# A change to a kernel

A Trainium2 kernel in Tile. Each change is traced through the code before it is run; then its result is given, and at the end why.

## The inputs

From the reference program:

~~~python
D_MODEL = 1024
BATCH = 1
SEQ = 1024
DEPTH = 1
DEC_BATCH = 1
DEC_SEQ = 256
PAST_LEN = 128
N_FGROUPS = 4
FGROUP_DIM = 64
F_WIDTH = N_FGROUPS * FGROUP_DIM
N_HEADS = 6
QK_NOPE_DIM = 128
QK_ROPE_DIM = 64
V_HEAD_DIM = 128
QK_HEAD_DIM = QK_NOPE_DIM + QK_ROPE_DIM
Q_LORA_RANK = 384
KV_LORA_RANK = 256
ATTN_WIDTH = N_HEADS * V_HEAD_DIM
MIX_WIDTH = F_WIDTH + ATTN_WIDTH
IN_WIDTH = F_WIDTH + Q_LORA_RANK + KV_LORA_RANK + QK_ROPE_DIM
D_FF = ((8 * D_MODEL // 3 + 255) // 256) * 256
ROPE_THETA = 10000.0
EPS = 1e-6
Q_BLOCK = 128
SM_SCALE = 1.0 / math.sqrt(QK_HEAD_DIM)
kernel_name = "fnet_mla_parallel_encoder"
_drawn_inputs = setup_inputs
def setup_inputs(seed: int = 0) -> dict:
    key = jax.random.key(seed)
    ks = jax.random.split(key, 16)
    f32 = jnp.float32
    def w(k, shape, fan_in):
        return jax.random.normal(k, shape, f32) * (fan_in ** -0.5)
    def gain(k, shape):
        return 1.0 + 0.02 * jax.random.normal(k, shape, f32)
    return {
        "x_prompt": jax.random.normal(ks[0], (BATCH, SEQ, D_MODEL), f32),
        "x_sample": jax.random.normal(ks[1], (DEC_BATCH, DEC_SEQ, D_MODEL), f32),
        "norm_mix_g": gain(ks[2], (DEPTH, D_MODEL)),
        "w_in": w(ks[3], (DEPTH, D_MODEL, IN_WIDTH), D_MODEL),
        "q_norm_g": gain(ks[4], (DEPTH, Q_LORA_RANK)),
        "w_q_up": w(ks[5], (DEPTH, Q_LORA_RANK, N_HEADS * QK_HEAD_DIM), Q_LORA_RANK),
        "kv_norm_g": gain(ks[6], (DEPTH, KV_LORA_RANK)),
        "w_kv_up": w(ks[7], (DEPTH, KV_LORA_RANK, N_HEADS * (QK_NOPE_DIM + V_HEAD_DIM)), KV_LORA_RANK),
        "w_out": w(ks[8], (DEPTH, MIX_WIDTH, D_MODEL), MIX_WIDTH),
        "norm_ffn_g": gain(ks[9], (DEPTH, D_MODEL)),
        "w_gate": w(ks[10], (DEPTH, D_MODEL, D_FF), D_MODEL),
        "w_up": w(ks[11], (DEPTH, D_MODEL, D_FF), D_MODEL),
        "w_down": w(ks[12], (DEPTH, D_FF, D_MODEL), D_FF),
        "final_norm_g": gain(ks[13], (D_MODEL,)),
    }
def setup_inputs(seed=0):
    import zlib
    import numpy as np
    out = dict(_drawn_inputs(seed))
    spreads = {}
    factors = {'norm_mix_g': 6.766,
     'q_norm_g': 8.0,
     'kv_norm_g': 8.0,
     'norm_ffn_g': 4.049,
     'final_norm_g': 2.742}
    for name, (base, spread) in spreads.items():
        noise = np.random.default_rng([zlib.crc32(name.encode()), seed]).standard_normal(out[name].shape)
        drawn = base * np.exp(spread * noise) if base else spread * noise
        out[name] = __import__('jax').numpy.asarray(drawn.astype(out[name].dtype))
    for name, factor in factors.items():
        out[name] = (out[name] * factor).astype(out[name].dtype)
    return out
~~~

## The kernel

This version passes the check below. Parts that the changes do not touch are left out, as marked.

~~~python
import math
from contextlib import ExitStack
import concourse.bass as bass
import concourse.tile as tile
from concourse import mybir
from concourse._compat import with_exitstack
from concourse.masks import make_identity
F32 = mybir.dt.float32
F32R = mybir.dt.float32r
AF = mybir.ActivationFunctionType
ALU = mybir.AluOpType
AX = mybir.AxisListType
P = 128
D = 1024
T = 1280
S0, S1 = 1024, 256
TC = [(0, 512), (512, 512), (1024, 256)]
KD = D // P
FW, QR, KVR, RD, VD = 256, 384, 256, 64, 128
H = 6
KQ, KKV = QR // P, KVR // P
# ... lines 22 to 25 left out
def f(ap):
    return ap.bitcast(F32)
@with_exitstack
def encoder_kernel(ctx, tc, A, out):
# ... lines 30 to 33 left out
                mybir.EngineType.PE,
                mybir.EngineType.Activation,
                mybir.EngineType.DVE,
                mybir.EngineType.Pool,
            }
        )
    )
# ... lines 41 to 47 stand in the diff
        return f"{s}_{uid[0]}"
    def wtile(shape, dt, s="w"):
        return sb.tile(shape, dt, tag="w", bufs=n_w, name=nm(s))
    def vtile(shape, dt, s="v"):
        return sb.tile(shape, dt, tag="s", bufs=n_s, name=nm(s))
    def pair(n, s):
        if n <= 256:
            t = vtile([P, 2, n], F32R, s)
            return (t[:, 0, :], t[:, 1, :])
        return (vtile([P, n], F32R, s), vtile([P, n], F32R, s))
# ... lines 58 to 64 stand in the diff
        return vtile(shape, F32, "araw")
    def bank(n=512, s="mm"):
        return ps.tile([P, n], F32, tag="mm", bufs=4, name=nm(s))
    def big(s="sc"):
        flip[0] ^= 1
        return ps.tile([P, 1024], F32, tag=f"sc{flip[0]}", bufs=1, name=nm(s))
    def act_copy(o, i, scale=None):
        if scale is None:
            nc.scalar.activation(o, i, AF.Copy)
        else:
            nc.scalar.activation(o, i, AF.Copy, scale=scale)
    def sub_lo(eng, o, i, hi):
        eng.tensor_tensor(o, i, f(hi), op=ALU.subtract)
# ... lines 78 to 86 stand in the diff
                nc.tensor.matmul(o[:, c], L[a], R[b][:, c], start=first and i == 0 and j == 0, stop=end, skip_group_check=again)
    nc.scalar.preload_act_table_set("natural_log_exp_and_others")
    ident = sb.tile([P, P], F32, name="ident")
    make_identity(nc, ident)
    ones_r = sb.tile([P, P], F32R, name="ones_r")
    nc.vector.memset(f(ones_r), 1.0)
    eps = sb.tile([P, 1], F32, name="eps")
    nc.vector.memset(eps, EPS)
    gains = sb.tile([P, 31], F32, name="gains")
    nc.scalar.dma_start(gains, A["gains"])
    g_mix, g_q, g_kv, g_ffn, g_fin = (
        gains[:, 0:8], gains[:, 8:11], gains[:, 11:13], gains[:, 13:21], gains[:, 21:29],
    )
    alt = sb.tile([P, 2], F32R, name="alt")
    act_copy(alt, gains[:, 29:31])
    rope_cs = vtile([P, 8, 2, 32], F32, "rope_cs")
    dft = pair(256, "dft")
    rcol = sb.tile([P, 10], F32, name="rcol")
    krst, krt, krw = {}, {}, {}
    def wload(src, n):
        r = wraw(n)
        nc.sync.dma_start(r, src)
        return r
    def wsplit(r, n):
        t = wtile([P, 2, n], F32R, "whl")
        act_copy(t[:, 0, :], r)
        sub_lo(nc.gpsimd, t[:, 1, :], r, t[:, 0, :])
        return t
    class Weights:
        def __init__(self, specs):
            self.specs, self.raw, self.hl, self.nl, self.ns, self.end = specs, {}, {}, 0, 0, len(specs)
        def load(self, upto):
            while self.nl < min(upto, self.end):
                src, n = self.specs[self.nl]
                self.raw[self.nl] = wload(src, n)
                self.nl += 1
        def split(self, upto, ahead=2):
            while self.ns < min(upto, len(self.specs)):
                self.load(self.ns + 1)
                self.hl[self.ns] = wsplit(self.raw.pop(self.ns), self.specs[self.ns][1])
                self.ns += 1
                self.load(self.ns + ahead)
        def get(self, i):
            assert i in self.hl, i
            return self.hl[i]
    class Rstd:
        def __init__(self, acc, n, dim):
            self.acc, self.n, self.dim = acc, n, dim
        def pre(self):
# ... lines 136 to 150 stand in the diff
            nc.scalar.activation(r0, a, AF.Exp, scale=-0.5)
            self.t = (b, a, r0)
        def post_op(self, i):
            n = self.n
            b, a, r0 = self.t
            if i == 0:
                self.v = vtile([P, n], F32, "var")
                nc.vector.tensor_scalar(self.v, b[:, :n], 1.0 / self.dim, EPS, op0=ALU.mult, op1=ALU.add)
            elif i == 1:
                nc.vector.tensor_tensor(a, r0, r0, op=ALU.mult)
            elif i == 2:
                nc.vector.scalar_tensor_tensor(a, a, -0.5, self.v, op0=ALU.mult, op1=ALU.mult)
            else:
                self.r = vtile([P, n], F32, "rstd")
                nc.vector.scalar_tensor_tensor(self.r, a, 1.5, r0, op0=ALU.add, op1=ALU.mult)
        def post(self):
            for i in range(4):
                self.post_op(i)
            return self.r
    WA, WB, wa2, wb2, wr = [None] * KD, [None] * KD, [None], [None], {}
    X, xr, xacc = {}, {}, {}
    def load_w(k):
        wr[k] = wraw(960)
        for c0, c1 in ((0, 512), (512, 960)) if k == 0 else ((0, 960),):
            nc.sync.dma_start(wr[k][:, c0:c1], A["w_in"][k * P : (k + 1) * P, c0:c1])
            if c0 == 0 and k < 2:
                load_x(0, k)
    def split_w(k, part):
        if part == 0:
            if k % 2 == 0:
                wa2[0] = wtile([P, 2, 2, 512], F32R, "wA")
            t = WA[k] = wa2[0][:, k % 2]
            r = wr[k][:, 0:512]
        else:
            if k % 2 == 0:
                wb2[0] = wtile([P, 2, 2, 448], F32R, "wB")
# ... lines 187 to 189 left out
        act_copy(t[:, 0, :], r, scale=g)
        nc.vector.scalar_tensor_tensor(t[:, 1, :], r, g, f(t[:, 0, :]), op0=ALU.mult, op1=ALU.subtract)
    def load_x(t, k):
        t0, n = TC[t]
        xr[t, k] = araw([P, n])
        nc.sync.dma_start(xr[t, k], A["x"][k * P : (k + 1) * P, t0 : t0 + n])
    def split_x(t, k, eng):
        n = TC[t][1]
        r = xr.pop((t, k))
        x = pair(n, "x")
# ... lines 200 to 214 left out
    rb, aout, raws, cacc, CN, U = {}, {}, {}, {}, {}, {}
# ... lines 216 to 231 left out
        rb[t] = xch[t].post()
# ... lines 233 to 265 left out
    def proj_U(t, j):
        b = bank()
        for k in range(KD):
            w = WB[k]
            L = sl(X[t, k], j * P, (j + 1) * P)
            mm3(b[:, :320], L, (w[:, 0, 128:448], w[:, 1, 128:448]), k == 0, k == KD - 1)
        ub[t, j] = b
    def evac_U(t, j):
# ... lines 274 to 287 left out
        src = b[:, 256:320].rearrange("p (a b) -> p a b", a=2)
        nc.vector.tensor_scalar(krw[t][:, j], src, r, None, op0=ALU.mult)
    def rope_k(t):
# ... lines 291 to 294 left out
        ca, sa = tmp([P, nj, 2, 32]), tmp([P, nj, 2, 32])
# ... lines 296 to 306 left out
    def fold_U(q, eng):
        a, b, c, d = (UQ[i] for i in range(4))
        if q == 0:
            for n, (x, y, op) in enumerate(
                ((a, d, ALU.add), (b, c, ALU.add), (a, d, ALU.subtract), (c, b, ALU.subtract))
            ):
                FU[n] = vtile([P, 512], F32, "fu")
                eng.tensor_tensor(FU[n], x, y, op=op)
            return
        i, op = (q - 1) // 2 * 2, ALU.add if q % 2 else ALU.subtract
        x, y = (a, c) if i == 0 else (b, d)
        e = vtile([P, 512], F32, "eu")
        eng.tensor_tensor(e, FU[i], FU[i + 1], op=op)
        eng.tensor_tensor(e[0:1, 0:256], x[0:1, 0:256], y[0:1, 0:256], op=op)
        if q % 2:
            eu2[0] = wtile([P, 2, 2, 512], F32R, "E")
        t = eu2[0][:, (q - 1) % 2]
        o = EU[q - 1] = (t[:, 0, :], t[:, 1, :])
        eng.tensor_copy(o[0], e)
        sub_lo(eng, o[1], e, o[0])
    def rcols(t):
        t0, n = TC[t]
        b = bank()
        nj = n // P
        for j in range(nj):
            nc.tensor.transpose(b[:, 32 * j : 32 * j + 32], rb[t][0:32, j * P : (j + 1) * P], ident[0:32, 0:32])
# ... lines 333 to 335 left out
    wkv = [(A["wkv"][:, 1024 * p : 1024 * (p + 1)], 1024) for p in range(3)]
    wspec = wkv[:1]
    ikv = [0]
    iq = len(wspec)
    wspec += [(A["wq"][:, 768 * i : min(768 * (i + 1), 3456)], min(768, 3456 - 768 * i)) for i in range(5)]
    ib = len(wspec)
    wspec += [(A["basis"][n * P : (n + 1) * P, :], 1024) for n in range(2)] + [(A["basis_s"], 512)]
# ... lines 343 to 349 stand in the diff
    W.end = idn
    def kr_transpose(t):
        t0, n = TC[t]
        b = bank()
        for j in range(n // P):
            src = krt[t][:, j].rearrange("p a c -> p (a c)")
            nc.tensor.transpose(b[:, j * P : (j + 1) * P], src, ident)
        krst[t] = vtile([P, n], F32R, "krst")
        act_copy(krst[t][0:64, :], b[0:64, :n])
        h = tmp([P, n], F32R)
        act_copy(h[64:128, :], b[64:128, :n])
        nc.vector.tensor_tensor(krst[t][64:128, :], b[64:128, :n], f(h[64:128, :]), op=ALU.subtract)
    def late_consts():
        nc.sync.dma_start(rope_cs.rearrange("p a b c -> p (a b c)"), A["rope"])
        d = tmp([P, 256])
        nc.sync.dma_start(d, A["dft"])
        act_copy(dft[0], d)
# ... lines 367 to 369 left out
    dummy = vtile([P, 512], F32R, "dummy")
    nc.vector.memset(f(dummy), 1.0)
    warm = bank()
    for i in range(9):
        nc.tensor.matmul(warm, ones_r, dummy, start=i == 0, stop=i == 8)
# ... lines 375 to 475 left out
    def q_rope(r, t):
        t0, n = TC[t]
        c0 = t0 if t < 2 else 0
        b = bank()
        for k in range(KQ):
            mm3(b[:, :n], wq_piece(r, (k * P, (k + 1) * P)), CN[t, k], k == 0, k == KQ - 1)
        s = vtile([P, n], F32, "qs")
        nc.vector.tensor_tensor(s, b[:, :n], rope_c[:, c0 : c0 + n], op=ALU.mult)
        w = vtile([P, n], F32, "qw")
        for lo, hi in ((slice(0, 64), slice(64, 128)), (slice(64, 128), slice(0, 64))):
            nc.vector.tensor_tensor(w[lo, :], b[hi, :n], rope_s[hi, c0 : c0 + n], op=ALU.mult)
        nc.gpsimd.tensor_tensor(s, s, w, op=ALU.add)
        nc.sync.dma_start(qd[r, t, 1], s)
    def q_nope(t, h):
        t0, n = TC[t]
        b = bank()
        for k in range(KQ):
            mm3(b[:, :n], wq_piece(3 + h, (k * P, (k + 1) * P)), CN[t, k], k == 0, k == KQ - 1)
        s = tmp([P, n])
        act_copy(s, b[:, :n])
        nc.scalar.dma_start(qd[h, t, 0], s)
    mixd = {}
    for c in range(8):
        for t, (t0, n) in enumerate(TC):
            mixd[c, t] = dr.tile([P, n], F32, name=f"mix{c}_{t}")
    def store_mix(c, t, s):
        nc.gpsimd.dma_start(mixd[c, t], s)
    def channel_dft(c, half, lo_hl, hi_hl, tl):
        Dc, Ds = sl(dft, 0, 128), sl(dft, 128, 256)
        s = bank()
        if half == 512:
            ab = big()
# ... lines 508 to 515 stand in the diff
        y = [tmp([P, half]) for _ in range(2)]
        act_copy(y[0][:, 0:1], a[:, 0:1])
        act_copy(y[1][:, 0:1], s[:, 0:1])
        def put(i, o, k0, k1, step):
            ks = slice(k0, k1, step)
            n = abs(k1 - k0)
            op = ALU.add if i else ALU.subtract
            nc.vector.tensor_tensor(y[i][:, o : o + n], a[:, ks], bs[:, ks], op=op)
        if len(tl) == 2:
            put(0, 1, 1, 257, 1)
            put(0, 257, 511, 256, -1)
            put(1, 1, 511, 255, -1)
            put(1, 257, 1, 256, 1)
            for i, t in enumerate(tl):
                store_mix(c, t, y[i])
        else:
            put(0, 1, 1, half, 1)
            put(1, 1, half - 1, 0, -1)
            for i in range(2):
                fresh.append((mixd[c, tl[0]][:, i * half : (i + 1) * half], y[i]))
    rd = {(h, t): dr.tile([1, TC[t][1]], F32, name=f"rs{h}_{t}") for h in range(H) for t in range(3)}
# ... lines 537 to 544 left out
    def kproj(h, t, now=True):
        t0, n = TC[t]
        w = W.get(ikv[h // 2])
# ... lines 548 to 555 left out
    def vproj(hp, t, j, now=True):
# ... lines 557 to 559 left out
        for kk in range(KKV):
            L = sl(CN[t, KQ + kk], j * P, (j + 1) * P)
            o = 512 + kk * 256
            mm3(b[:, :256], L, (w[:, 0, o : o + 256], w[:, 1, o : o + 256]), kk == 0, kk == KKV - 1)
        for a in range(2):
# ... lines 565 to 567 left out
            v, src = sl(Vt[h, t], j * P, (j + 1) * P), b[:, a * P : (a + 1) * P]
# ... lines 569 to 603 left out
    class Block:
# ... lines 605 to 638 left out
        def exp(self, i):
            b, w = self.sc.pop(i)
            if i == 0:
                self.sums = sb.tile([P, 4, 2], F32, tag="sm", bufs=4, name=nm("sm"))
            sm = self.sums[:, i, :]
            self.done += 1
            if not self.moved:
                if i % 2 == 0:
                    make = wtile if w > 256 else vtile
# ... lines 648 to 652 left out
                self.parts = [wtile([P, 2, 8, 4, 32], F32, "P") for _ in range(2)]
            src = b.rearrange("p (k c j) -> p k c j", c=4, j=32)
# ... lines 655 to 659 left out
        def inverse(self):
            r = sb.tile([P, 4], F32, tag="rs", bufs=4, name=nm("rs"))
            q = self.nq
            if self.moved:
                nc.vector.tensor_tensor(r[:, :q], self.sums[:, :q, 0], self.sums[:, :q, 1], op=ALU.add)
                nc.vector.reciprocal(r[:, :q], r[:, :q])
            else:
                nc.vector.reciprocal(r[:, :q], self.sums[:, :q, 0])
            nc.sync.dma_start(rd[self.h, self.t].rearrange("o (q p) -> p (o q)", p=P), r[:, :q])
        def spread(self):
            self.r = vtile([P, self.n], F32, "r")
            nc.sync.dma_start(self.r, rd[self.h, self.t].broadcast_to([P, self.n]))
        def move(self, a):
            if a % 2 == 0:
                self.Y.append(wtile([P, 2, 8, 4, 32], F32, "Y"))
            for c in range(4):
                nc.sync.dma_start(
                    self.Y[a // 2][32 * c : 32 * c + 32, a % 2], self.parts[c // 2][32 * a : 32 * a + 32, c % 2]
                )
        def squares(self, kp):
            o = wraw(1024)
            for a in range(2):
                src = self.Y[a][:, :, 2 * kp : 2 * kp + 2].rearrange("p a k q i -> p (k q) a i")
                dst = o.rearrange("p (k a i) -> p k a i", a=4, i=32)[:, :, 2 * a : 2 * a + 2, :]
                nc.vector.transpose(dst, src)
            return o[:, 0:512], o[:, 512:1024]
        def trans(self, kc):
            b = bank()
            for j in range(self.nq):
                nc.tensor.transpose(b[:, j * P : (j + 1) * P], self.P[j][:, kc * P : (kc + 1) * P], ident)
            return b[:, : self.n]
        def pv(self, kc, pt):
            if self.acc is None:
# ... lines 693 to 699 stand in the diff
                if (self.h, self.t) in KEPT:
                    o = MX[2 + self.h, self.t] = pair(self.n, "mx")
                    act_copy(o[0], s)
                    sub_lo(nc.vector, o[1], s, o[0])
                else:
                    fresh.append((mixd[2 + self.h, self.t], s))
    blocks = [Block(h, t) for h in range(H) for t in range(3)]
    S = [(n, i) for n, b in enumerate(blocks) for i in range(b.nq)]
    V = [(b, kp) for b in blocks for kp in range(b.nk // 2)]
    extra = {}
    first = {}
    for s, (n, i) in enumerate(S):
        first.setdefault(n, s)
    def at(s, fn):
        extra.setdefault(s, []).append(fn)
    for n, b in enumerate(blocks):
        if n + 1 < len(blocks):
            nx = blocks[n + 1]
            at(max(first[n] - QL, 0), lambda nx=nx: qload(nx.h, nx.t))
            for i in range(2):
                at(first[n + 1] - 2 - QS + i, lambda nx=nx, i=i: qsplit(nx.h, nx.t, i))
        if b.t == 1 and b.h % 2 == 0 and b.h + 2 < H:
            at(first[n], lambda h=b.h: W.load(ikv[h // 2 + 1] + 1))
            at(first[n] + 6, lambda h=b.h: W.split(ikv[h // 2 + 1] + 1, 0))
        if b.t == 1:
            h = b.h + 1
            if h < H:
                fl = [lambda h=h, t=t: kproj(h, t, False) for t in range(3)]
                if h % 2 == 0:
                    fl += [lambda h=h, t=t, j=j: vproj(h // 2, t, j, False) for t in range(3) for j in range(TC[t][1] // P)]
                for k, fn in enumerate(fl):
                    at(first[n] + k * 6 // len(fl), fn)
# ... lines 732 to 744 left out
        for _ in range(min(k, len(moves))):
            b, a = moves.pop(0)
            b.move(a)
    def step(cur, more=()):
        nonlocal pend, prev, turned, count
        new, turned, pop, room = list(turned), [], None, 1
        count += 1
        full, last = False, None
        heads, short[:] = short[:], []
        while V and room > 0:
# ... lines 755 to 757 left out
            if b.moved and b.ready is not None and count >= b.ready:
                pop = V.pop(0)
# ... lines 760 to 771 left out
        for pt, (b, kc, src) in zip(pts, new):
# ... lines 773 to 776 left out
        for pt, (b, kc, src) in zip(pts, new):
# ... lines 778 to 781 left out
        if prev is not None:
            last = blocks[prev[0]]
# ... lines 784 to 789 left out
        for b, kc, pt in pend:
# ... lines 791 to 864 left out
    R, Rh = [], {}
    for c in range(2):
        r = big()
        for j in range(2):
            w = W.get(ib + j)
            for q in range(4):
                qs = slice(q * 256, (q + 1) * 256)
                L = sl(EU[q], j * 256 + c * P, j * 256 + (c + 1) * P)
# ... lines 873 to 882 left out
        for hf in range(2):
            Rh[c, hf] = pair(512, "R")
            src = r[:, hf * 512 : (hf + 1) * 512].rearrange("p (a k) -> p a k", a=2)
# ... lines 886 to 892 left out
    for c in range(2):
        for n in range(2):
            L = sl(U[n], c * P, (c + 1) * P)
# ... lines 896 to 912 left out
    Ha, Hb, HV, hacc, HN = {}, {}, {}, {}, {}
    hd = [dr.tile([P, 1024], F32, name=f"hd{m}") for m in range(8)]
    hd2 = dr.tile([P, 8, 256], F32, name="hd2")
    def hview(m, t):
        if (m, t) in HV:
            return HV[m, t]
        if t < 2:
            return Ha[m // 2][:, m % 2, t * 512 : (t + 1) * 512]
        return Hb[0][:, m, :]
    def square_sum(acc, m, t):
        n = TC[t][1]
        if m == 0:
            acc[t] = vtile([P, n], F32, "hacc")
            nc.scalar.activation(acc[t], hview(m, t), AF.Square)
        else:
            q = tmp([P, n])
            nc.scalar.activation(q, hview(m, t), AF.Square)
            nc.gpsimd.tensor_tensor(acc[t], acc[t], q, op=ALU.add)
    xres = {}
    def load_res(m, t):
        t0, n = TC[t]
        xres[m, t] = araw([P, n])
        nc.sync.dma_start(xres[m, t], A["x"][m * P : (m + 1) * P, t0 : t0 + n])
    def out_proj(w, m, t):
        n = TC[t][1]
        b = bank()
        for c in range(8):
            mm3(b[:, :n], (w[:, 0, c * P : (c + 1) * P], w[:, 1, c * P : (c + 1) * P]), MX[c, t], c == 0, c == 7)
        if t == 0 and m % 2 == 0:
            Ha[m // 2] = wtile([P, 2, 1024], F32, "h")
        elif t == 2 and m == 0:
            Hb[0] = wtile([P, 8, 256], F32, "hb")
        nc.vector.tensor_tensor(hview(m, t), b[:, :n], xres.pop((m, t)), op=ALU.add)
        square_sum(hacc, m, t)
        if t == 1:
# ... lines 948 to 979 stand in the diff
        load_res(m + 1, 0) if m < 7 else load_res(0, 1)
        out_proj(W.get(io + m), m, 0)
        step(None)
        mload(m, 1) if m < 7 else None
        mload(m, 2) if m < 7 else None
        if m:
            msplit(m - 1, 1, nc.vector)
            msplit(m - 1, 2, nc.vector)
# ... lines 988 to 1024 stand in the diff
        if q < 2 * NB and q not in raws2:
            src = A["w_up" if q % 2 else "w_gate"]
            raws2[q] = [wload(src[f_ * P : (f_ + 1) * P, :], 1024) for f_ in (q // 2 * 2, q // 2 * 2 + 1)]
    def prep(upto):
        while done[0] < min(upto, len(seq)):
            n = done[0]
            fp, k, name = seq[n]
# ... lines 1032 to 1074 stand in the diff
        gate = state[fp, 0]
        fa, fb = 2 * fp, 2 * fp + 1
        add = lambda o, x, y: nc.vector.tensor_tensor(o, x, y, op=ALU.add)
        def finish(key, dst):
            if k == 0:
                nc.scalar.activation(st[key], st[key], AF.Silu)
            else:
                put(dst, st[key], gate[key])
        if name == "A11":
# ... lines 1084 to 1104 stand in the diff
        elif name == "S3":
            block_product(st["Y"], L, B["T3"], True, True)
            add(st["22"], st["22"], st["Y"])
            finish("22", ad[fb, 1])
        elif name == "S4":
            block_product(st["Z"], L, B["B22"], False, True)
            add(st["12"], st["21"], st["Z"])
            finish("12", ad[fa, 1])
        elif name == "A22":
# ... lines 1114 to 1145 stand in the diff
            for t in range(2):
                araws[f_, t] = araw([P, 512])
                nc.sync.dma_start(araws[f_, t], ad[f_, t])
        araws[2 * fp, 2] = araw([P, 512])
        nc.sync.dma_start(araws[2 * fp, 2], ad2[fp])
    def split_a(fp, t):
        for f_ in (2 * fp, 2 * fp + 1)[: 2 if t < 2 else 1]:
            o = split(pair(512, "at"), araws.pop((f_, t)), nc.vector)
            if t < 2:
                AT[f_, t] = o
            else:
                AT[f_, 2], AT[f_ + 1, 2] = sl(o, 0, 256), sl(o, 256, 512)
    def down(fps, m, t):
        o = bank()[:, : TC[t][1]]
        fs = [f_ for fp in fps for f_ in (2 * fp, 2 * fp + 1)]
# ... lines 1161 to 1190 stand in the diff
        k = len(ms)
        o = vtile([P, k, n], F32, "o")
        for i, m in enumerate(ms):
            g = g_fin[:, m : m + 1]
            if on_pool:
                nc.gpsimd.tensor_tensor(o[:, i], hg[t, m], fch[t].r, op=ALU.mult)
            else:
                nc.vector.scalar_tensor_tensor(o[:, i], hview(m, t), g, fch[t].r, op0=ALU.mult, op1=ALU.mult)
        nc.sync.dma_start(out[ms[0] * P : (ms[-1] + 1) * P, t0 : t0 + n].rearrange("(k p) n -> p k n", p=P), o)
    def scale_h(t, m):
        hg[t, m] = vtile([P, TC[t][1]], F32, "hg")
        act_copy(hg[t, m], hview(m, t), scale=g_fin[:, m : m + 1])
# ... lines 1203 to 1246 stand in the diff
    out_norm(2, (2, 3))
    out_norm(2, (4,))
    out_norm(2, (7,), True)
def _order():
    import numpy as np
    a = np.arange(256)
    b = np.concatenate([[256], np.arange(511, 256, -1)])
    return np.concatenate([a, b, a + 512, b + 512])
def _layout(inputs):
# ... lines 1256 to 1272 left out
    w_out = g("w_out")[0].reshape(8, 128, 8, 128).transpose(2, 1, 0, 3).reshape(1024, 1024)
# ... lines 1274 to 1295 left out
    c1, s1 = cs[:, 0].T, cs[:, 1].T
# ... lines 1297 to 1306 left out
def kernel(**inputs):
# ... lines 1308 to 1312 left out
    A = {
# ... lines 1314 to 1324 left out
~~~

## The check

Each version is built for the chip and then run in the instruction-level simulator with its race detector on. The run must end, and the outputs must be finite and agree with the reference within bounds. A version can fail by a data race, a semaphore race, a deadlock, NaN or inf, wrong values, a read of memory that it has not written, or a refusal by the build. The simulator fills memory that was never written with NaN and refuses most reads of bytes that still belong to an earlier tile. Tile gives a tile its slot at its first write; tiles of one tag take their slots in the order in which the code first writes them, while other ready work may be reordered; a deadlock over slots is found when the kernel is built.

## Change 1, to the kernel above

~~~diff
--- before.py
+++ after.py
@@ -41,7 +41,7 @@
     sb = ctx.enter_context(tc.tile_pool(name="sb", bufs=1))
     ps = ctx.enter_context(tc.tile_pool(name="ps", bufs=1, space=bass.MemoryType.PSUM))
     dr = ctx.enter_context(tc.tile_pool(name="dr", bufs=1, space=bass.MemoryType.DRAM))
-    n_w, n_s = 9, 61
+    n_w, n_s = 9, 60
     uid, flip = [0], [0]
     def nm(s):
         uid[0] += 1
@@ -58,7 +58,7 @@
     def sl(hl, a, b):
         return (hl[0][:, a:b], hl[1][:, a:b])
     def tmp(shape, dt=F32, s="tmp"):
-        return sb.tile(shape, dt, tag="tmp", bufs=4, name=nm(s))
+        return sb.tile(shape, dt, tag="tmp", bufs=5, name=nm(s))
     def wraw(n):
         return sb.tile([P, n], F32, tag="wraw", bufs=4, name=nm("wraw"))
     def araw(shape):
@@ -78,9 +78,9 @@
     def split_ps(hl, src):
         act_copy(hl[0], src)
         sub_lo(nc.vector, hl[1], src, hl[0])
-    def mm3(o, L, R, first, last, again=False):
+    def mm3(o, L, R, first, last, again=False, whole=False):
         n = o.shape[-1]
-        parts = [slice(0, 256), slice(256, 512)] if n == 512 else [slice(0, n)]
+        parts = [slice(0, 256), slice(256, 512)] if n == 512 and not whole else [slice(0, n)]
         for i, (a, b) in enumerate(((0, 0), (0, 1), (1, 0))):
             for j, c in enumerate(parts):
                 end = last and i == 2 and j == len(parts) - 1
@@ -136,15 +136,19 @@
             self.hl = pair(self.n, "ssq")
             act_copy(self.hl[0], self.acc)
             sub_lo(nc.vector, self.hl[1], self.acc, self.hl[0])
-        def mid(self):
+        def sum(self, b):
             n = self.n
-            b = bank()
             if isinstance(self.acc, list):
                 for i, q in enumerate(self.acc):
                     nc.tensor.matmul(b[:, :n], f(ones_r), q, start=i == 0, stop=i == len(self.acc) - 1)
             else:
                 nc.tensor.matmul(b[:, :n], ones_r, self.hl[0], start=True, stop=False)
                 nc.tensor.matmul(b[:, :n], ones_r, self.hl[1], start=False, stop=True)
+        def mid(self, b=None):
+            n = self.n
+            if b is None:
+                b = bank()
+                self.sum(b)
             a = vtile([P, n], F32, "ln")
             nc.scalar.activation(a, b[:, :n], AF.Ln, bias=eps, scale=1.0 / self.dim)
             r0 = vtile([P, n], F32, "r0")
@@ -343,7 +347,7 @@
     ikv += [len(wspec), len(wspec) + 1]
     wspec += wkv[1:]
     io = len(wspec)
-    wspec += [(A["w_out"][m * P : (m + 1) * P, :], 1024) for m in range(8)] * 3
+    wspec += [(A["w_out"][m * P : (m + 1) * P, :], 1024) for m in range(8)] * 2
     idn = len(wspec)
     wspec += [(A["w_down"][ff * P : (ff + 1) * P, :], 1024) for ff in range(NF)]
     W = Weights(wspec)
@@ -508,8 +512,8 @@
             a, b = ab[:, 0:512], ab[:, 512:1024]
         else:
             a, b = bank(), bank()
-        mm3(a[:, :half], Dc, lo_hl, True, True)
-        mm3(b[:, :half], Ds, hi_hl, True, True)
+        mm3(a[:, :half], Dc, lo_hl, True, True, whole=True)
+        mm3(b[:, :half], Ds, hi_hl, True, True, whole=True)
         mm3(s[:, 0:2], Dc, sl(hi_hl, 0, 2), True, True)
         bs = tmp([P, half])
         act_copy(bs, b[:, :half])
@@ -693,7 +697,7 @@
                 self.acc = bank()
             kt, j = (kc // 4, kc % 4) if self.t < 2 else (2, kc)
             v = Vt[self.h, kt]
-            mm3(self.acc[:, : self.n], sl(v, j * P, (j + 1) * P), pt, kc == 0, kc == self.nk - 1)
+            mm3(self.acc[:, : self.n], sl(v, j * P, (j + 1) * P), pt, kc == 0, kc == self.nk - 1, whole=True)
             if kc == self.nk - 1:
                 s = tmp([P, self.n])
                 nc.vector.tensor_tensor(s, self.acc[:, : self.n], self.r, op=ALU.mult)
@@ -948,32 +952,31 @@
             nc.sync.dma_start(hd[m], Ha[m // 2][:, m % 2, :])
         elif t == 2 and m == 7:
             nc.sync.dma_start(hd2, Hb[0])
-    hch, C0 = {}, {}
-    def scaled(m, t, make):
-        c = make([P, TC[t][1]], F32, "c")
+    hch = {}
+    def scaled(o, m, t):
         g = g_ffn[:, m : m + 1]
-        nc.vector.scalar_tensor_tensor(c, hview(m, t), g, hch[t].r, op0=ALU.mult, op1=ALU.mult)
-        return c
+        nc.vector.scalar_tensor_tensor(o, hview(m, t), g, hch[t].r, op0=ALU.mult, op1=ALU.mult)
     def split(o, c, eng):
         act_copy(o[0], c)
         sub_lo(eng, o[1], c, o[0])
         return o
     B = {k: [None] * 4 for k in ("B11", "B21", "B22", "T1", "T2", "T3", "T4")}
-    tt = {}
-    def combos(j):
-        ca, cb = scaled(j, 1, vtile), scaled(j + 4, 1, vtile)
-        s1, s2, s3, s4 = (vtile([P, 512], F32, "ts") for _ in range(4))
-        c0, c1 = C0.pop(j), C0.pop(j + 4)
-        nc.vector.tensor_tensor(s1, ca, c0, op=ALU.subtract)
-        nc.vector.tensor_tensor(s2, cb, s1, op=ALU.subtract)
-        nc.vector.tensor_tensor(s3, cb, ca, op=ALU.subtract)
-        nc.vector.tensor_tensor(s4, c1, s2, op=ALU.subtract)
-        if j % 2 == 0:
-            for k in ("T3", "T4"):
-                tt[k] = wtile([P, 2, 2, 512], F32R, "tt")
-        for i, (k, c) in enumerate((("T2", s2), ("T1", s1), ("T3", s3), ("B22", cb), ("T4", s4))):
-            o = (tt[k][:, j % 2, 0], tt[k][:, j % 2, 1]) if k in tt else pair(512, "b")
-            B[k][j] = split(o, c, nc.gpsimd if k == "B22" else nc.vector)
+    C0 = {}
+    def low(c):
+        return (vtile([P, 512], F32R, "b"), c)
+    def split_block(k, eng):
+        for o in B[k]:
+            split(o, f(o[1]), eng)
+    def chunk0(m):
+        C0[m] = vtile([P, 512], F32R, "b")
+        scaled(f(C0[m]), m, 0)
+    def parts0(m):
+        B["B21" if m > 3 else "B11"][m % 4] = split(pair(512, "b"), f(C0[m]), nc.gpsimd if m > 3 else nc.vector)
+    def plain2(m):
+        g = g_ffn[:, m : m + 1]
+        o = HN[m, 2] = pair(256, "hn")
+        act_copy(o[0], hview(m, 2), scale=g)
+        nc.vector.scalar_tensor_tensor(o[1], hview(m, 2), g, f(o[0]), op0=ALU.mult, op1=ALU.subtract)
     load_res(0, 0)
     for m in range(8):
         W.split(io + m + 2)
@@ -988,37 +991,36 @@
     assert not V and not pend
     hch[0] = Rstd(hacc[0], 512, D)
     hch[0].pre()
-    for m in range(8):
-        W.split(io + 8 + m + 2)
-        load_res(m + 1, 1) if m < 7 else load_res(0, 2)
-        out_proj(W.get(io + 8 + m), m, 1)
+    for m in range(10):
+        W.split(min(io + 8 + m + 2, idn))
+        if m < 8:
+            load_res(m + 1, 1) if m < 7 else None
+            out_proj(W.get(io + 8 + m), m, 1)
+        if m == 7:
+            hch[1] = Rstd(hacc[1], 512, D)
+            hch[1].pre()
+        if m > 0 and m < 9:
+            load_res(m - 1, 2)
+        if m == 9:
+            hch[1].mid()
+        if m > 1:
+            out_proj(W.get(io + 6 + m), m - 2, 2)
+            plain2(m - 2)
         if m == 0:
             hch[0].mid()
             hch[0].post()
         elif m < 5:
-            for k in (m - 1, m + 3):
-                C0[k] = scaled(k, 0, vtile)
-            for k in (m - 1, m + 3):
-                B["B11" if k < 4 else "B21"][k % 4] = split(pair(512, "b"), C0[k], nc.vector if k < 4 else nc.gpsimd)
-    hch[1] = Rstd(hacc[1], 512, D)
-    hch[1].pre()
-    for m in range(8):
-        W.split(min(io + 16 + m + 2, idn))
-        load_res(m + 1, 2) if m < 7 else None
-        out_proj(W.get(io + 16 + m), m, 2)
-        if m == 0:
-            hch[1].mid()
-            hch[1].post()
-        elif m in (2, 4, 6):
-            combos(m // 2 - 1)
-    hch[2] = Rstd(hacc[2], 256, D)
-    hch[2].pre()
+            chunk0(m - 1)
+            chunk0(m + 3)
+        for k in {4: (0,), 5: (1,), 6: (2, 3), 7: (4,), 8: (5, 6), 9: (7,)}.get(m, ()):
+            parts0(k)
     NB = NF // 2
     ad = {(f_, t): dr.tile([P, 512], F32, name=f"a{f_}_{t}") for f_ in range(NF) for t in range(2)}
     ad2 = [dr.tile([P, 512], F32, name=f"b{fp}") for fp in range(NB)]
-    NAMES = ("A11", "S2", "S1", "A12", "S3", "S4", "A21", "A22")
-    LATE = ("S2", "S1", "S3", "S4", "A21", "A22")
-    seq = [(0, k, n) for n in ("A11", "A12") for k in (0, 1)] + [(0, k, n) for k in (0, 1) for n in LATE]
+    FIRST = ("A11", "A12", "A21", "A22")
+    LATE = ("S2", "S1", "S3", "S4", "A22")
+    NAMES = ("A11", "A21", "S2", "S1", "A12", "S3", "S4", "A22")
+    seq = [(0, k, n) for n in FIRST + LATE for k in (0, 1)]
     seq += [(fp, k, n) for fp in range(1, NB) for k in (0, 1) for n in NAMES]
     raws2, piece, sums, done = {}, {}, {}, [0]
     def load_pair(q):
@@ -1032,43 +1034,53 @@
             q = 2 * fp + k
             load_pair(q)
             ra, rb = raws2[q]
-            blocks2 = {"A11": ra[:, :512], "A12": ra[:, 512:], "A21": rb[:, :512], "A22": rb[:, 512:]}
-            def made(x, y, op):
-                s = tmp([P, 512])
-                nc.vector.tensor_tensor(s, x, y, op=op)
-                return s
+            blk = {"A11": ra[:, :512], "A12": ra[:, 512:], "A21": rb[:, :512], "A22": rb[:, 512:]}
+            blk |= {"S3": blk["A11"], "S1": blk["A21"], "S4": blk["A12"], "S2": sums.get(q)}
+            eng = nc.vector if fp else nc.gpsimd
+            def made(o, x, y, op):
+                eng.tensor_tensor(blk[o], blk[x], blk[y], op=op)
             if name == "S2":
-                sums["S1"] = made(blocks2["A21"], blocks2["A22"], ALU.add)
-                sums["S2"] = made(sums["S1"], blocks2["A11"], ALU.subtract)
-            elif name == "S3":
-                sums["S3"] = made(blocks2["A11"], blocks2["A21"], ALU.subtract)
+                made("S3", "A11", "A21", ALU.subtract)
+                made("S1", "A21", "A22", ALU.add)
+                blk["S2"] = sums[q] = tmp([P, 512])
+                made("S2", "A22", "S3", ALU.subtract)
             elif name == "S4":
-                sums["S4"] = made(blocks2["A12"], sums["S2"], ALU.subtract)
-            src = blocks2[name] if name in blocks2 else sums[name]
+                made("S4", "A12", "S2", ALU.subtract)
             if n % 2 == 0:
                 piece["tile"] = wtile([P, 2, 2, 512], F32R, "wo")
             o = piece["tile"][:, n % 2]
-            piece[n] = split((o[:, 0], o[:, 1]), src, nc.gpsimd)
+            piece[n] = split((o[:, 0], o[:, 1]), blk[name], nc.gpsimd)
             done[0] += 1
-            if name == "A22":
+            if name == "A22" and (fp or n > 8):
                 load_pair(q + 2)
     state = {}
     def block_product(o, L, R, first, last, again=None):
         for j in range(4):
             ks = slice(j * P, (j + 1) * P)
             mm3(o, (L[0][:, ks], L[1][:, ks]), R[j], first and j == 0, last and j == 3, not first if again is None else again)
-    def rest(st, name, L):
-        if name not in ("A11", "A12", "A21", "A22"):
+    def rest(n):
+        fp, k, name = seq[n]
+        if name not in FIRST:
             return
-        if "G" not in st:
+        st, L = state[fp, k], piece[n]
+        if name == "A11":
             st["G"] = bank()
         i, h = int(name[1]) - 1, int(name[2]) - 1
         R = [HN[4 * h + j, 2] for j in range(4)]
         block_product(st["G"][:, i * 256 : (i + 1) * 256], L, R, name == "A11", i == 1 or h == 1, i == 1)
+        if name == "A22":
+            g = st["2"] = tmp([P, 2, 256])
+            r = hch[2].r.rearrange("p (o n) -> p o n", o=1).broadcast_to([P, 2, 256])
+            nc.vector.tensor_tensor(g, st["G"].rearrange("p (o n) -> p o n", o=2), r, op=ALU.mult)
+            g = st["2"] = g.rearrange("p o n -> p (o n)")
+            if k == 0:
+                nc.scalar.activation(g, g, AF.Silu)
+            else:
+                put(ad2[fp], g, state[fp, 0]["2"])
     def put(dst, o, g):
         nc.vector.tensor_tensor(g, g, o, op=ALU.mult)
         nc.sync.dma_start(dst, g)
-    def run(n, chunk2=True):
+    def run(n):
         fp, k, name = seq[n]
         L = piece[n]
         st = state.setdefault((fp, k), {})
@@ -1084,21 +1096,27 @@
             xy = big()
             st["X"], st["Y"] = xy[:, :512], xy[:, 512:]
             block_product(st["X"], L, B["B11"], True, True)
-            st["12"] = vtile([P, 512], F32, "c12")
+            if fp:
+                e = wtile([P, 4, 512], F32, "e")
+                st["12"], st["21"], st["22"], st["11"] = (e[:, i] for i in range(4))
+            else:
+                st["12"] = tmp([P, 512])
             act_copy(st["12"], st["X"])
         elif name == "S2":
             block_product(st["Y"], L, B["T2"], True, True)
-            st["21"] = vtile([P, 512], F32, "c21")
+            if not fp:
+                e = wtile([P, 2, 512], F32, "e")
+                st["21"], st["22"] = (e[:, i] for i in range(2))
             add(st["21"], st["12"], st["Y"])
         elif name == "S1":
             st["Z"] = bank()
             block_product(st["Z"], L, B["T1"], True, True)
-            st["22"] = vtile([P, 512], F32, "c22")
             add(st["22"], st["21"], st["Z"])
         elif name == "A12":
             block_product(st["X"], L, B["B21"], False, True)
             if k == 0:
-                st["11"] = vtile([P, 512], F32, "c11")
+                if not fp:
+                    st["11"] = tmp([P, 512])
                 nc.scalar.activation(st["11"], st["X"], AF.Silu)
             else:
                 put(ad[fa, 0], st["X"], gate["11"])
@@ -1114,32 +1132,58 @@
             block_product(st["Y"], L, B["T4"], False, True)
             add(st["21"], st["21"], st["Y"])
             finish("21", ad[fb, 0])
-        if chunk2:
-            rest(st, name, L)
-            if name == "A22":
-                if k == 0:
-                    st["2"] = vtile([P, 512], F32, "g2")
-                    nc.scalar.activation(st["2"], st["G"], AF.Silu)
-                else:
-                    put(ad2[fp], st["G"], gate["2"])
     load_pair(0)
     load_pair(1)
     prep(4)
-    combos(3)
-    run(0, False)
-    run(1, False)
+    run(0)
+    run(1)
+    hch[1].post()
+    for j in range(4):
+        B["T3"][j], B["B22"][j] = low(vtile([P, 512], F32R, "b")), low(vtile([P, 512], F32R, "b"))
+        scaled(f(B["T3"][j][1]), j, 1)
+        scaled(f(B["B22"][j][1]), j + 4, 1)
+    hch[2] = Rstd(hacc[2], 256, D)
+    hch[2].pre()
+    run(2)
     hch[2].mid()
+    prep(8)
+    def combine(o, x, y):
+        nc.vector.tensor_tensor(f(o), f(x), f(y), op=ALU.subtract)
+    t4 = wtile([P, 4, 512], F32R, "t4")
+    for j in range(4):
+        ca, cb = B["T3"][j][1], B["B22"][j][1]
+        B["T1"][j] = low(C0.pop(j))
+        combine(B["T1"][j][1], ca, B["T1"][j][1])
+        B["T2"][j] = low(vtile([P, 512], F32R, "b"))
+        combine(B["T2"][j][1], cb, B["T1"][j][1])
+        B["T4"][j] = (t4[:, j], C0.pop(j + 4))
+        combine(B["T4"][j][1], B["T4"][j][1], B["T2"][j][1])
+    split_block("T2", nc.vector)
+    run(3)
     hch[2].post()
-    for m in range(8):
-        HN[m, 2] = split(pair(256, "hn"), scaled(m, 2, tmp), nc.gpsimd if m % 2 else nc.vector)
-    run(2, False)
-    run(3, False)
-    prep(8)
-    for n in (0, 2, 1, 3):
-        rest(state[0, n % 2], seq[n][2], piece[n])
-    for n in range(4, len(seq)):
+    rest(0)
+    rest(2)
+    split_block("T1", nc.vector)
+    rest(1)
+    rest(3)
+    prep(10)
+    for j in range(4):
+        combine(B["T3"][j][1], B["B22"][j][1], B["T3"][j][1])
+    for n in range(4, 8):
+        rest(n)
+    prep(14)
+    split_block("T3", nc.vector)
+    run(8)
+    run(9)
+    split_block("B22", nc.vector)
+    run(10)
+    run(11)
+    split_block("T4", nc.vector)
+    for n in range(12, len(seq)):
         prep(n + 6)
         run(n)
+        if seq[n][0]:
+            rest(n)
     AT, araws = {}, {}
     def load_a(fp):
         for f_ in (2 * fp, 2 * fp + 1):
@@ -1161,30 +1205,55 @@
         for f_ in fs:
             w = W.get(idn + f_)
             mm3(o, (w[:, 0, m * P : (m + 1) * P], w[:, 1, m * P : (m + 1) * P]), AT[f_, t], f_ == fs[0], f_ == fs[-1])
-        nc.vector.tensor_tensor(hview(m, t), hview(m, t), o, op=ALU.add)
+        if fs[0] == 0:
+            if t < 2:
+                HV[m, t] = vtile([P, 512], F32, "h2")
+            elif m % 2 == 0:
+                h2 = vtile([P, 2, 256], F32, "h2")
+                HV[m, 2], HV[m + 1, 2] = h2[:, 0], h2[:, 1]
+            if m % 2:
+                act_copy(HV[m, t], o)
+            else:
+                nc.vector.tensor_copy(HV[m, t], o)
+        else:
+            nc.vector.tensor_tensor(hview(m, t), hview(m, t), o, op=ALU.add)
+    hres = {}
+    def load_h(m):
+        for t in range(2):
+            hres[m, t] = araw([P, 512])
+            nc.sync.dma_start(hres[m, t], hd[m][:, t * 512 : (t + 1) * 512])
+        hres[m, 2] = araw([P, 256])
+        nc.sync.dma_start(hres[m, 2], hd2[:, m, :])
+    def add_res(m):
+        for t in range(3):
+            nc.gpsimd.tensor_tensor(HV[m, t], HV[m, t], hres.pop((m, t)), op=ALU.add)
+    LAST = (NB - 3, NB - 2, NB - 1)
     load_a(0)
     for t in range(3):
         split_a(0, t)
-    for t in range(2):
-        for m in range(8):
-            HV[m, t] = vtile([P, 512], F32, "h2")
-            nc.sync.dma_start(HV[m, t], hd[m][:, t * 512 : (t + 1) * 512])
-    for m in range(0, 8, 2):
-        h2 = vtile([P, 2, 256], F32, "h2")
-        nc.sync.dma_start(h2, hd2[:, m : m + 2, :])
-        HV[m, 2], HV[m + 1, 2] = h2[:, 0], h2[:, 1]
     W.end = len(wspec)
     W.split(idn + 2)
     load_a(1)
-    for fp in range(NB - 2):
+    for fp in range(LAST[0]):
+        final = fp == LAST[0] - 1
         for t in range(3):
             split_a(fp + 1, t)
+            if final and t:
+                split_a(fp + 1 + t, 0)
             for m in range(8):
                 down((fp,), m, t)
                 if t == 0 and m == 2:
                     W.split(idn + 2 * fp + 4)
-                if t == 1 and m == 0:
+                if m == 0 and (t == 0 if final else t == 1):
                     load_a(fp + 2)
+                if m == 1 and t == 1 and final:
+                    load_a(fp + 3)
+                if final and t == 1 and m == 5 or final and t == 2 and m == 2:
+                    W.split(idn + 2 * fp + 4 + 2 * t)
+                if t == 1 and m == 4:
+                    load_h(fp)
+                if t == 0 and m == 0 and 0 < fp:
+                    add_res(fp - 1)
     fch, facc, hg = {}, {}, {}
     def out_norm(t, ms, on_pool=False):
         t0, n = TC[t]
@@ -1203,44 +1272,53 @@
     def end_chunk(t):
         fch[t] = Rstd(facc[t], TC[t][1], D)
         fch[t].pre()
-    fps = (NB - 2, NB - 1)
-    for t in range(3):
-        split_a(NB - 1, t)
-    W.split(len(wspec))
+    add_res(LAST[0] - 1)
     for m in range(8):
-        down(fps, m, 0)
+        down(LAST, m, 0)
+        if m in (1, 4):
+            split_a(LAST[1 + m // 4], 1)
         square_sum(facc, m, 0)
     end_chunk(0)
+    split_a(LAST[1], 2)
     for m in range(8):
-        down(fps, m, 1)
+        down(LAST, m, 1)
         square_sum(facc, m, 1)
+        if m == 1:
+            fch[0].mid()
         if m == 2:
-            fch[0].mid()
-        if m > 2 and m < 7:
-            fch[0].post_op(m - 3)
+            fch[0].post()
+            split_a(LAST[2], 2)
+            for k in range(4, 8):
+                scale_h(0, k)
+        if 2 < m < 7:
+            out_norm(0, (m - 3,))
+            out_norm(0, (m + 1,), True)
     end_chunk(1)
-    for m in range(4, 8):
-        scale_h(0, m)
-    for m in range(4):
-        out_norm(0, (m,))
-        out_norm(0, (m + 4,), True)
-    sq = []
+    sq, b2 = [], None
     for m in range(8):
-        down(fps, m, 2)
+        down(LAST, m, 2)
         sq.append(vtile([P, 256], F32, "sq"))
         nc.scalar.activation(sq[m], hview(m, 2), AF.Square)
         if m == 1:
             fch[1].mid()
+        if m == 2:
             fch[1].post()
             for k in range(4, 8):
                 scale_h(1, k)
-        if m > 3:
-            out_norm(1, (m,), True)
-            out_norm(1, (m - 4,))
-    fch[2] = Rstd(sq, 256, D)
-    fch[2].mid()
-    for m in range(5, 8):
-        scale_h(2, m)
+            b2 = bank()
+        if 2 < m < 7:
+            out_norm(1, (m - 3,))
+            out_norm(1, (m + 1,), True)
+        if m > 1:
+            for i in ((0, 1) if m == 2 else (m - 1,)):
+                nc.tensor.matmul(b2[:, :256], f(ones_r), sq[i], start=i == 0, stop=False)
+        if m == 6:
+            for k in (5, 6):
+                scale_h(2, k)
+    nc.tensor.matmul(b2[:, :256], f(ones_r), sq[7], start=False, stop=True)
+    fch[2] = Rstd(None, 256, D)
+    fch[2].mid(b2)
+    scale_h(2, 7)
     fch[2].post()
     out_norm(2, (5, 6), True)
     out_norm(2, (0, 1))
~~~

### Trace

1. Hunks in diff order.
- `n_s` goes from 61 to 60 (tag `s`), and `tmp` bufs go from 4 to 5.
- `mm3` gains `whole`, so one N=512 matmul is possible. It is used in `channel_dft` and `pv`.
- `Rstd.mid` is split into `sum(b)` and `mid(b=None)`.
- `w_out` specs are repeated 2 times instead of 3.
- `combos` goes. `low`, `split_block`, `chunk0`, `parts0` and `plain2` come in (tag `s`).
- The out-projection loop for t=1 and t=2 is merged over m in 0..9.
- The `seq` order changes, and the weight sums other than S2 are made in place in `raws2`.
- `rest` now multiplies by `hch[2].r`. Gate temporaries move to `tmp` and `w` tiles.
- The start of the gate phase is reordered, with `t4` as a `w` tile.
- `down` creates `HV` at fp 0. The residual is added by `load_h` and `add_res`.
- The tail runs three blocks in `LAST`, and `b2` gathers the last sum.

2. Pool bytes. Tag `s` tiles are at most [P,512] F32, 2048 bytes per partition, and `tmp` [P,512] is also 2048 bytes. One slot leaves `s` and one joins `tmp`, so the sum does not grow. New `w` tiles `e` and `t4`, [P,4,512], are 8192 bytes, the same as the [P,2,2,512] pieces already in that tag. No space fault follows.

3. `whole=True` gives one N=512 fp32 output of 2 KiB. The PSUM page of the Trainium skill allows one bank per matmul, and `ab[:, 0:512]` and `bank()` are each exactly one bank. The start flag then falls on the only part with i=0, j=0. This closes.

4. Out-projection indices. With m from 0 to 9, t=1 uses `W.get(io + 8 + m)` for m=0..7, which is io+8..io+15. The t=2 chunk uses `W.get(io + 6 + m)` for m=2..9, again io+8..io+15. The specs end at io+16 = idn. `load_res(m - 1, 2)` for m=1..8 fills rows 0..7, each one iteration before `out_proj(..., m - 2, 2)`. All names exist before their reads.

5. Chunk 0. `chunk0` at m=1..4 makes 0 and 4, 1 and 5, 2 and 6, 3 and 7. `parts0` runs 0 at m=4, 1 at m=5, 2 and 3 at m=6, 4 at m=7, 5 and 6 at m=8, and 7 at m=9. Every `C0` is written first. `parts0` makes a fresh `pair(512, "b")`, which is two `s` tiles, and keeps `C0[m]` itself alive.

6. Arithmetic of the combinations. T1 = ca - c0 in place in `C0[j]`; T2 = cb - T1; T4 = c1 - T2 in place in `C0[j+4]`. These precede `split_block("T2")`, so full values are read. T3 = cb - ca comes later, before either `split_block("T3")` or `split_block("B22")`, and `ca` has by then served T1. The values match the deleted `combos`.

7. Weight sums. S3 = A11 - A21 overwrites A11, S1 = A21 + A22 overwrites A21, and S2 = A22 - S3 equals the old S1 - A11. In `seq`, A11 and A21 are split before S2 in both orders, and A12 before S4. No source is lost.

8. Is the rate of chunk 2 still applied? `plain2` drops it from `HN`, and `rest` at A22 multiplies G by `hch[2].r` broadcast over two halves of 256 columns. The product sums over features and the rate is per token, so the value agrees. It also means that `hch[2].r` is read at A22 of every block: `if seq[n][0]: rest(n)` covers fp=1 to 10 (D_FF 2816, NF 22, NB 11).

9. That lengthened life raises a question about tag `s`: do 60 slots hold everything that lasts through the gate phase? Per j of 0..3:
- B11: `pair(512, "b")`, 2 tiles.
- B21: 2 tiles.
- T3: `low(vtile(...))`, a new hi tile and the given one, 2 tiles.
- B22: 2 tiles.
- T1: `low(C0.pop(j))`, 2 tiles.
- T2: 2 tiles.
- T4: hi in `t4` (tag `w`), lo in `C0.pop(j + 4)`, 1 tile.

That is 13 per j, 52 in all. `HN[m, 2] = pair(256, "hn")` takes the n <= 256 branch, one [P,2,256] tile each, 8 in all, making 60. `self.r = vtile([P, n], F32, "rstd")` for `hch[2]` is also tag `s`: 61.

10. Can one of the 61 be released before the last is claimed? The last `s` tiles to be first written among them are the four B22 hi tiles, in `split_block("B22", nc.vector)` after `run(9)`. By then `hch[2].post()` has written `r` (after `run(3)`). The reads of `r` for fp >= 1 follow in program order.
Each B key is used at every fp: S3 and S4 use T3 and B22 as printed, A12 uses B21, S1 uses T1, S2 uses T2, A11 uses B11, and T4 comes after them. `HN` is read by `rest` for every fp. So all 52 + 8 + 1 are released only after the last block.

11. Could the scheduler save it by reordering? The fourth B22 hi tile needs a slot. A slot opens only when a listed tile has its last reader, and every listed tile has readers at fp=10.
Those readers include, for B22, S4 with `block_product(st["Z"], L, B["B22"], ...)`. The A22 read of `r` at fp=10 uses pieces in tag `w`, which are claimed in code order behind earlier pieces whose S4 reader needs B22. Earlier pieces cannot be released before that product. `t4` and the `e` tiles occupy `w` besides.
The nine `w` slots cannot hold all later pieces, so reordering cannot run ahead to fp=10. The cycle is closed: B22 hi waits for a slot, the slot waits for block 10, and block 10 waits for B22.

12. Did the earlier version have the same load? There T3 and T4 sat in `tt` in tag `w`, leaving 5 keys of 8 tiles, 40, plus 8 `HN`. The rate of chunk 2 ended with `scaled`, and up to several `c12`-style tiles took the rest of 61. So the old resident load was 48, and the new one is 61.

13. Remaining places. In tag `tmp`, `12` twice, `sums` twice and `st["2"]` twice make 6 against 5 at `rest(7)`. The S4 subtraction that ends `sums` takes no new slot and could be issued earlier, so this is tight but not certain to stop. In the tail, `HV` 20, AT about 14 and araws fit in 60. `add_res` 0..7 covers every row once. `b2` gets start at i=0 and stop at `sq[7]`.

14. Weighing. The arithmetic and indices close. The slot count of tag `s` does not: 61 tiles that must coexist against 60 slots, on any schedule. The forecast is a deadlock over slots, found at build.

Verdict before the run: it deadlocks (chance of passing: 6 in 100).

### Result

The version deadlocked.

~~~text
DeadlockException: Deadlock detected!
Tile wraw_1481_7707 (needed by I-7708, InstDMACopy from kernel.py::108) is waiting for a slot of tag 'wraw' of pool 'sb' (bufs=4); all of that tag's slots are held by wraw_1416_7216, wraw_1417_7218, wraw_1418_7220, wraw_1419_7222.
Tile b_1443_7315 (needed by I-7635, InstActivation from kernel.py::73) is waiting for a slot of tag 's' of pool 'sb' (bufs=60); all of that tag's slots are held by b_1330_6476, b_1331_6478, b_1342_6575, b_1343_6577, b_1353_6674, b_1354_6676, b_1364_6773, b_1365_6775, b_1366_6777, b_1367_6778, b_1376_6874, b_1377_6875, b_1386_6971, b_1387_6972, b_1388_6975, b_1389_6976, b_1398_7071, b_1399_7072, b_1404_7109, b_1405_7110, b_1406_7113, b_1407_7114, b_1414_7157, b_1415_7158, b_1428_7294, b_1429_7295, b_1430_7296, b_1431_7297, b_1432_7300, b_1433_7301, b_1434_7302, b_1435_7303, b_1436_7306, b_1437_ [cut]
If the tiles on a line above must be live at the same time, raise bufs= for their tag or give some of them another tag.
  line 1396, in kernel: with tile.TileContext(nc) as tc:
~~~

## Why change 1 failed

Another version passed the same check. Against the failing version (the hunks that bear on the fault; one other is left out):

~~~diff
--- before.py
+++ after.py
@@ -101,6 +101,7 @@
     act_copy(alt, gains[:, 29:31])
     rope_cs = vtile([P, 8, 2, 32], F32, "rope_cs")
     dft = pair(256, "dft")
+    r2 = sb.tile([P, 256], F32, name="r2")
     rcol = sb.tile([P, 10], F32, name="rcol")
     krst, krt, krw = {}, {}, {}
     def wload(src, n):
@@ -131,7 +132,7 @@
             return self.hl[i]
     class Rstd:
         def __init__(self, acc, n, dim):
-            self.acc, self.n, self.dim = acc, n, dim
+            self.acc, self.n, self.dim, self.out = acc, n, dim, None
         def pre(self):
             self.hl = pair(self.n, "ssq")
             act_copy(self.hl[0], self.acc)
@@ -165,7 +166,7 @@
             elif i == 2:
                 nc.vector.scalar_tensor_tensor(a, a, -0.5, self.v, op0=ALU.mult, op1=ALU.mult)
             else:
-                self.r = vtile([P, n], F32, "rstd")
+                self.r = vtile([P, n], F32, "rstd") if self.out is None else self.out
                 nc.vector.scalar_tensor_tensor(self.r, a, 1.5, r0, op0=ALU.add, op1=ALU.mult)
         def post(self):
             for i in range(4):
@@ -1139,25 +1140,26 @@
     run(1)
     hch[1].post()
     for j in range(4):
-        B["T3"][j], B["B22"][j] = low(vtile([P, 512], F32R, "b")), low(vtile([P, 512], F32R, "b"))
-        scaled(f(B["T3"][j][1]), j, 1)
-        scaled(f(B["B22"][j][1]), j + 4, 1)
+        B["T3"][j], B["B22"][j] = low(vtile([P, 512], F32, "c")), low(vtile([P, 512], F32, "c"))
+        scaled(B["T3"][j][1], j, 1)
+        scaled(B["B22"][j][1], j + 4, 1)
     hch[2] = Rstd(hacc[2], 256, D)
+    hch[2].out = r2
     hch[2].pre()
     run(2)
     hch[2].mid()
     prep(8)
     def combine(o, x, y):
-        nc.vector.tensor_tensor(f(o), f(x), f(y), op=ALU.subtract)
-    t4 = wtile([P, 4, 512], F32R, "t4")
+        nc.vector.tensor_tensor(o, x, y, op=ALU.subtract)
+    t4, t4r = wtile([P, 4, 512], F32R, "t4"), wtile([P, 4, 512], F32, "t4r")
     for j in range(4):
         ca, cb = B["T3"][j][1], B["B22"][j][1]
         B["T1"][j] = low(C0.pop(j))
         combine(B["T1"][j][1], ca, B["T1"][j][1])
-        B["T2"][j] = low(vtile([P, 512], F32R, "b"))
+        B["T2"][j] = low(vtile([P, 512], F32, "c"))
         combine(B["T2"][j][1], cb, B["T1"][j][1])
-        B["T4"][j] = (t4[:, j], C0.pop(j + 4))
-        combine(B["T4"][j][1], B["T4"][j][1], B["T2"][j][1])
+        B["T4"][j] = (t4[:, j], t4r[:, j])
+        combine(t4r[:, j], C0.pop(j + 4), B["T2"][j][1])
     split_block("T2", nc.vector)
     run(3)
     hch[2].post()
~~~

The message names `b_1443_7315`, wanted by an `InstActivation` (the `act_copy` in `split`). Names in the T3/B22 loop run four per j from `b_1428`, so `b_1443` is the hi tile that `low` creates for `B["B22"][3]`, first written in `split_block("B22", nc.vector)`.

Tag `s` then holds 51 `b` tiles: 24 from `chunk0` and `parts0`, 15 of the 16 T3/B22 tiles, 4 T1 hi, 8 T2. The 8 `HN` pairs and the `rstd` of `hch[2]` make 60 (this tally is from the code; the list is cut). All 61 are read until the last block: `rest` now multiplies by `hch[2].r` at every A22, so that tile no longer dies early. No slot opens before S4, and S4 needs the missing tile. The rule, a tile takes its slot at first write and keeps it until its last access, is Tile's; the message says the slots are full. The `wraw` wait is likely downstream, since `raws2` waits for later splits.

The repair cures it: `r2`, `hch[2].out = r2` and the choice in `post_op` take the rate out of tag `s`, which by itself brings 61 down to 52 + 8 = 60. The printed lines also write the T4 values to `t4r` in tag `w`, so that `C0.pop(j + 4)` has its last reader in `combine`. Whether the splits then claim other `s` tiles depends on lines not printed, so the passing version's exact total is not shown, and `r2` alone was not run.

On a chip. The build stops while the instructions are being ordered, so no program exists and nothing reaches a chip.

The trace in hindsight. Steps 8 to 11 decided it: the rate's life now reaches the last block, and 52 + 8 + 1 is 61 against 60. The message confirms the last claimant, the fourth B22 hi tile.

Step 13 is false in "AT about 14": at m = 4 of `down(LAST, m, 0)` the printed splits hold 10 for `LAST[0]` and 8 each for the other two, 26. The verdict did not rest on it. Its open doubt about six `tmp` tiles against 5 is settled for the build: those lines stand unchanged in the passing version. The tail also stands there.

To carry over. When a change makes a value needed by every later block while a tag is cut to nearly the resident count, list every tile of that tag read until the last block, the small rate tile included, and compare the total with `bufs`.
